# Re-plan of the recurrence's PSUM pools (chain double-buffered, tail output sharing the prep pool), with retuned stream delays and fill balance

A Trainium2 kernel in Tile, reviewed for correctness before it was run.

## The reference

~~~python
import math
import jax, jax.numpy as jnp
from jax import lax
import numpy as np
D_MODEL = 1024
BATCH = 1
SEQ = 1024
DEPTH = 1
DEC_BATCH = 8
DEC_SEQ = 16
PAST_LEN = 256
CHUNK = 64
HEAD_DIM = 64
N_HEADS_A = D_MODEL // HEAD_DIM
WIDTH_A = N_HEADS_A * HEAD_DIM
DECAY_LORA = 64
ICLR_LORA = 64
WIDTH_B = D_MODEL
CONV_W = 3
PLE_DIM = 256
EPS = 1e-6
GN_EPS = 64e-5
DECAY_SCALE = math.exp(-0.5)
SHIFT_COLS = 3 * WIDTH_A + DECAY_LORA + ICLR_LORA + WIDTH_A
CONV_COLS = 4 * WIDTH_B
GATE_COLS = 2 * D_MODEL
IN_COLS = SHIFT_COLS + CONV_COLS + GATE_COLS
kernel_name = "rwkv7_shortconv_gated_merge_stream_step"
def rmsnorm(x, g):
    xf = x.astype(jnp.float32)
    y = xf * lax.rsqrt(jnp.mean(xf * xf, axis=-1, keepdims=True) + EPS)
    return (y * g.astype(jnp.float32)).astype(x.dtype)
def wkv7_scan(S0, r, w, kh, a, v, kt):
    def step(S, inp):
        r_t, w_t, kh_t, a_t, v_t, kt_t = inp
        sa = jnp.einsum('bhvk,bhk->bhv', S, kh_t)
        S = (S * w_t[:, :, None, :]
             - sa[..., None] * (a_t * kh_t)[:, :, None, :]
             + v_t[..., None] * kt_t[:, :, None, :])
        y_t = jnp.einsum('bhvk,bhk->bhv', S, r_t)
        return S, y_t
    xs = (jnp.moveaxis(r, 1, 0), jnp.moveaxis(w, 1, 0), jnp.moveaxis(kh, 1, 0),
          jnp.moveaxis(a, 1, 0), jnp.moveaxis(v, 1, 0), jnp.moveaxis(kt, 1, 0))
    S, ys = lax.scan(step, S0, xs)
    return jnp.moveaxis(ys, 0, 1), S
def hybrid_layer(x, p, wkv0, shift0, conv0, g_norm, w_in, mu_shift, w_decay0, w_decay2,
                 w_iclr0, w_iclr2, k_removal, k_replace, r_bonus, gn_w, gn_b, conv_w,
                 w_o_a, w_o_b, w_out, g_ple, w_ple_gate, w_ple):
    B_, T, _ = x.shape
    f32 = jnp.float32
    h = rmsnorm(x, g_norm)
    proj = h @ w_in
    pa = proj[..., :SHIFT_COLS]
    pb = proj[..., SHIFT_COLS:SHIFT_COLS + CONV_COLS]
    pg = proj[..., SHIFT_COLS + CONV_COLS:]
    pa_prev = jnp.concatenate([shift0[:, None, :].astype(pa.dtype), pa[:, :-1]], axis=1)
    pa_mix = pa + mu_shift * (pa_prev - pa)
    new_shift = pa[:, -1]
    r, k, v, w_lr, a_lr, z_a = jnp.split(
        pa_mix, [WIDTH_A, 2 * WIDTH_A, 3 * WIDTH_A, 3 * WIDTH_A + DECAY_LORA,
                 3 * WIDTH_A + DECAY_LORA + ICLR_LORA], axis=-1)
    r, k, v = r.astype(f32), k.astype(f32), v.astype(f32)
    d = w_decay0.astype(f32) + jnp.tanh(w_lr.astype(f32)) @ w_decay2.astype(f32)
    w = jnp.exp(-DECAY_SCALE * jax.nn.sigmoid(d))
    a = jax.nn.sigmoid(w_iclr0.astype(f32) + a_lr.astype(f32) @ w_iclr2.astype(f32))
    kappa = k * k_removal.astype(f32)
    kt = k * (1.0 + (a - 1.0) * k_replace.astype(f32))
    hs = (B_, T, N_HEADS_A, HEAD_DIM)
    r_h, w_h, a_h, v_h, kt_h = (t.reshape(hs) for t in (r, w, a, v, kt))
    kap_h = kappa.reshape(hs)
    kh_h = kap_h / jnp.maximum(jnp.linalg.norm(kap_h, axis=-1, keepdims=True), 1e-12)
    y, S = wkv7_scan(wkv0.astype(f32), r_h, w_h, kh_h, a_h, v_h, kt_h)
    mu = jnp.mean(y, axis=-1, keepdims=True)
    var = jnp.mean(jnp.square(y - mu), axis=-1, keepdims=True)
    yn = ((y - mu) * lax.rsqrt(var + GN_EPS)).reshape(B_, T, WIDTH_A)
    yn = yn * gn_w.astype(f32) + gn_b.astype(f32)
    bonus = jnp.sum(r_h * kt_h * r_bonus.astype(f32), axis=-1, keepdims=True) * v_h
    o_a = (yn + bonus.reshape(B_, T, WIDTH_A)).astype(x.dtype) * jax.nn.silu(z_a)
    out_a = o_a @ w_o_a
    gb, gc, xb, z_b = jnp.split(pb, 4, axis=-1)
    u = gc * xb
    u_pad = jnp.concatenate([conv0.astype(u.dtype), u], axis=1)
    cv = sum(conv_w[j] * u_pad[:, j:j + T] for j in range(CONV_W))
    new_conv = u_pad[:, -(CONV_W - 1):]
    out_b = (gb * cv * jax.nn.silu(z_b)) @ w_o_b
    g_a, g_b = jnp.split(jax.nn.sigmoid(pg), 2, axis=-1)
    x = x + (g_a * out_a + g_b * out_b) @ w_out
    x = x + jax.nn.sigmoid(rmsnorm(x, g_ple) @ w_ple_gate) * (p @ w_ple)
    return x, S.astype(x.dtype), new_shift, new_conv
def setup_inputs(seed: int = 0) -> dict:
    key = jax.random.key(seed)
    ks = jax.random.split(key, 32)
    nrm = lambda k, s, sc=1.0: jax.random.normal(k, s, jnp.float32) * sc
    L = DEPTH
    return {
        "x_prompt": nrm(ks[0], (BATCH, SEQ, D_MODEL)),
        "x_sample": nrm(ks[1], (DEC_BATCH, DEC_SEQ, D_MODEL)),
        "state_wkv": nrm(ks[2], (L, DEC_BATCH, N_HEADS_A, HEAD_DIM, HEAD_DIM), 0.5),
        "state_shift": nrm(ks[3], (L, DEC_BATCH, SHIFT_COLS)),
        "state_conv": nrm(ks[4], (L, DEC_BATCH, CONV_W - 1, WIDTH_B)),
        "p_prompt": nrm(ks[5], (L, BATCH, SEQ, PLE_DIM)),
        "p_sample": nrm(ks[6], (L, DEC_BATCH, DEC_SEQ, PLE_DIM)),
        "g_norm": 1.0 + nrm(ks[7], (L, D_MODEL), 0.02),
        "w_in": nrm(ks[8], (L, D_MODEL, IN_COLS), D_MODEL ** -0.5),
        "mu_shift": jax.random.uniform(ks[9], (L, SHIFT_COLS), jnp.float32),
        "w_decay0": jax.random.uniform(ks[10], (L, WIDTH_A), jnp.float32, -2.0, 2.0),
        "w_decay2": nrm(ks[11], (L, DECAY_LORA, WIDTH_A), 0.3 * DECAY_LORA ** -0.5),
        "w_iclr0": nrm(ks[12], (L, WIDTH_A), 0.1),
        "w_iclr2": nrm(ks[13], (L, ICLR_LORA, WIDTH_A), 0.3 * ICLR_LORA ** -0.5),
        "k_removal": 0.85 + nrm(ks[14], (L, WIDTH_A), 0.02),
        "k_replace": 1.0 + nrm(ks[15], (L, WIDTH_A), 0.02),
        "r_bonus": nrm(ks[16], (L, N_HEADS_A, HEAD_DIM), 0.1),
        "gn_w": 1.0 + nrm(ks[17], (L, WIDTH_A), 0.02),
        "gn_b": nrm(ks[18], (L, WIDTH_A), 0.01),
        "conv_w": nrm(ks[19], (L, CONV_W, WIDTH_B), CONV_W ** -0.5),
        "w_o_a": nrm(ks[20], (L, WIDTH_A, D_MODEL), WIDTH_A ** -0.5),
        "w_o_b": nrm(ks[21], (L, WIDTH_B, D_MODEL), WIDTH_B ** -0.5),
        "w_out": nrm(ks[22], (L, D_MODEL, D_MODEL), D_MODEL ** -0.5),
        "g_ple": 1.0 + nrm(ks[23], (L, D_MODEL), 0.02),
        "w_ple_gate": nrm(ks[24], (L, D_MODEL, D_MODEL), D_MODEL ** -0.5),
        "w_ple": nrm(ks[25], (L, PLE_DIM, D_MODEL), PLE_DIM ** -0.5),
        "g_final": 1.0 + nrm(ks[26], (D_MODEL,), 0.02),
    }
def reference(x_prompt, x_sample, state_wkv, state_shift, state_conv, p_prompt, p_sample,
              g_norm, w_in, mu_shift, w_decay0, w_decay2, w_iclr0, w_iclr2, k_removal,
              k_replace, r_bonus, gn_w, gn_b, conv_w, w_o_a, w_o_b, w_out, g_ple,
              w_ple_gate, w_ple, g_final):
    Bp = x_prompt.shape[0]
    xp, xs = x_prompt, x_sample
    wkv_p, shift_p, conv_p, wkv_s, shift_s, conv_s = [], [], [], [], [], []
    for i in range(DEPTH):
        params = (g_norm[i], w_in[i], mu_shift[i], w_decay0[i], w_decay2[i], w_iclr0[i],
                  w_iclr2[i], k_removal[i], k_replace[i], r_bonus[i], gn_w[i], gn_b[i],
                  conv_w[i], w_o_a[i], w_o_b[i], w_out[i], g_ple[i], w_ple_gate[i], w_ple[i])
        wkv0 = jnp.zeros((Bp, N_HEADS_A, HEAD_DIM, HEAD_DIM), jnp.float32)
        shift0 = jnp.zeros((Bp, SHIFT_COLS), xp.dtype)
        conv0 = jnp.zeros((Bp, CONV_W - 1, WIDTH_B), xp.dtype)
        xp, s1, s2, s3 = hybrid_layer(xp, p_prompt[i], wkv0, shift0, conv0, *params)
        wkv_p.append(s1); shift_p.append(s2); conv_p.append(s3)
        xs, t1, t2, t3 = hybrid_layer(xs, p_sample[i], state_wkv[i], state_shift[i],
                                      state_conv[i], *params)
        wkv_s.append(t1); shift_s.append(t2); conv_s.append(t3)
    y_prompt = rmsnorm(xp, g_final)
    y_sample = rmsnorm(xs, g_final)
    return (y_prompt, y_sample,
            jnp.stack(wkv_p), jnp.stack(shift_p), jnp.stack(conv_p),
            jnp.stack(wkv_s), jnp.stack(shift_s), jnp.stack(conv_s))
_first_inputs = setup_inputs
def setup_inputs(seed=0):
    import zlib
    import numpy as np
    out = dict(_first_inputs(seed))
    spreads = {}
    factors = {}
    for name, (base, spread) in spreads.items():
        noise = np.random.default_rng([zlib.crc32(name.encode()), seed]).standard_normal(out[name].shape)
        drawn = base * np.exp(spread * noise) if base else spread * noise
        out[name] = __import__('jax').numpy.asarray(drawn.astype(out[name].dtype))
    for name, factor in factors.items():
        out[name] = (out[name] * factor).astype(out[name].dtype)
    return out
_narrow_inputs = setup_inputs
def setup_inputs(seed=0):
    out = dict(_narrow_inputs(seed))
    wider = {'k_removal': 12.0,
     'k_replace': 3.11,
     'gn_w': 12.0,
     'gn_b': 12.0,
     'g_ple': 12.0,
     'g_final': 3.15}
    for name, times in wider.items():
        mean = out[name].mean()
        out[name] = (mean + times * (out[name] - mean)).astype(out[name].dtype)
    return out
_drawn_inputs = setup_inputs
def setup_inputs(seed=0):
    import zlib
    import numpy as np
    out = dict(_drawn_inputs(seed))
    spreads = {}
    factors = {}
    for name, (base, spread) in spreads.items():
        noise = np.random.default_rng([zlib.crc32(name.encode()), seed]).standard_normal(out[name].shape)
        drawn = base * np.exp(spread * noise) if base else spread * noise
        out[name] = __import__('jax').numpy.asarray(drawn.astype(out[name].dtype))
    for name, factor in factors.items():
        out[name] = (out[name] * factor).astype(out[name].dtype)
    return out
~~~

## The kernel before

This version passed the check below.

Parts that the change does not touch are left out, as marked.

~~~python
import math
from contextlib import ExitStack
import numpy as np
import concourse.bass as bass
import concourse.tile as tile
from concourse import mybir
F32 = mybir.dt.float32
F16 = mybir.dt.float16
F32R = mybir.dt.float32r
I32 = mybir.dt.int32
AF = mybir.ActivationFunctionType
ALU = mybir.AluOpType
AX = mybir.AxisListType
PSUM = bass.MemoryType.PSUM
D = 1024
KT = 8
NTOK = 1152
BLOCKS = [(0, 512), (1024, 128), (512, 512)]
BL3 = [(0, 384), (384, 384), (768, 384)]
RN = 512
RBUF = RN + 8
WS = 256.0
IWS = 1.0 / WS
EPS = 1e-6
GN_EPS = 64e-5
CDEC = math.exp(-0.5)
T_R, T_K, T_V, T_L, T_ZA, T_B, T_C, T_XB, T_ZB, T_GA, T_GB = 0, 8, 16, 24, 25, 33, 41, 49, 57, 65, 73
PN = {}
# ... lines 29 to 33 left out
NPAR = _off
CPK = (("onesb", 128), ("seq4", 4))
CPH = (("sm_p", 256), ("sm_s", 256), ("lv", 384), ("lvt", 384), ("i64", 64), ("scan", 512), ("scan_s", 128))
DENSE, MORE = "dense", "more"
def constants():
# ... lines 39 to 42 left out
    same = ii // 16 == tt // 16
    for nm, ok in (("sm_p", same | True), ("sm_s", same)):
        st, inc = (ii < tt) & ok, (ii <= tt) & ok
        c[nm] = np.concatenate([inc, st, st, inc], 1)
# ... lines 47 to 55 left out
def build(nc, tc, I, O):
    with ExitStack() as top:
        _build(nc, tc, I, O, top)
def _build(nc, tc, I, O, top):
    V, A, G, PE, SP = nc.vector, nc.scalar, nc.gpsimd, nc.tensor, nc.sync
    pe = [0.0, None]
    def cols(x):
        return math.prod(x.shape[1:])
    def spent(lhsT, rhs, f32):
# ... lines 65 to 67 left out
        if mode != (128, 128):
            t /= 2
        if mode != pe[1] and pe[1] is not None:
            t += 100
        pe[1] = mode
        pe[0] += t / 1000
    def mm(out, lhsT, rhs, start, stop):
        spent(lhsT, rhs, lhsT.dtype == F32)
        PE.matmul(out, lhsT, rhs, start=start, stop=stop)
    def tr(out, in_, ident_):
        pe[0] += 0.14
        PE.transpose(out, in_, ident_)
    const = top.enter_context(tc.tile_pool(name="const", bufs=1))
    dram = top.enter_context(tc.tile_pool(name="dram", bufs=1, space=bass.MemoryType.DRAM))
    small = top.enter_context(tc.tile_pool(name="small", bufs=2))
    psd = top.enter_context(tc.tile_pool(name="psd", bufs=2, space=PSUM))
    psp = top.enter_context(tc.tile_pool(name="psp", bufs=2, space=PSUM))
    psa = top.enter_context(tc.tile_pool(name="psa", bufs=2, space=PSUM))
    psc = top.enter_context(tc.tile_pool(name="psc", bufs=1, space=PSUM))
    psy = top.enter_context(tc.tile_pool(name="psy", bufs=1, space=PSUM))
    ident = const.tile([128, 128], F32, tag="ident", name="ident")
    SP.dma_start(ident, I["c_ident"])
    par = const.tile([128, NPAR], F32, tag="par", name="par")
    SP.dma_start(par, I["params"])
    ones1 = const.tile([128, 1], F32, tag="ones1", name="ones1")
    V.memset(ones1, 1.0)
# ... lines 94 to 96 left out
    mum = const.tile([128, 33], F32, tag="mum", name="mum")
    V.tensor_scalar(out=mum, in0=par[:, 0:33], scalar1=-IWS, scalar2=IWS, op0=ALU.mult, op1=ALU.add)
    zmu = const.tile([128, 2, 8], F32, tag="zmu", name="zmu")
    V.tensor_scalar(out=zmu[:, 0, :], in0=par[:, T_ZA:T_ZA + 8], scalar1=0.5, scalar2=None, op0=ALU.mult)
    V.tensor_scalar(out=zmu[:, 1, :], in0=mum[:, T_ZA:T_ZA + 8], scalar1=0.5, scalar2=None, op0=ALU.mult)
    half = const.tile([128, 4, 8], F32, tag="half", name="half")
# ... lines 103 to 106 left out
    def rsqrt(x, n, tag):
        y = small.tile([128, n], F32, tag="nr" + tag, name="nr" + tag)
        a = small.tile([128, n], F32, tag="na" + tag, name="na" + tag)
# ... lines 110 to 116 left out
    def load_w(src, nm):
        wpool, WR = wcur
        st = wpool.tile([128, KT, 128], F32, tag="wst", name="wst" + nm, bufs=2)
        SP.dma_start(st, src)
        hi = wpool.tile([128, KT, 128], F16, tag="whi", name="whi" + nm, bufs=WR)
        lo = wpool.tile([128, KT, 128], F16, tag="wlo", name="wlo" + nm, bufs=WR)
        A.activation(hi, st, AF.Copy, scale=WS)
        V.scalar_tensor_tensor(out=lo, in0=st, scalar=WS, in1=hi, op0=ALU.mult, op1=ALU.subtract)
        return hi, lo
    wcur = [None, 6]
    hpool = top.enter_context(tc.tile_pool(name="hpool", bufs=1))
    hx = hpool.tile([128, KT, NTOK], F32, tag="hx", name="hx")
# ... lines 129 to 132 left out
    def dense_parts(w, blk, nm):
        n = blk[1]
        hi, lo = w
        for k in range(KT):
            yield DENSE if k == 0 else MORE
            if k == 0:
                ps = psd.tile([128, 512], F32, tag="d", name="d" + nm)
# ... lines 140 to 150 left out
    C = {}
    packs = []
    for nm_, names, t in (("cpk", CPK, F32), ("cph", CPH, F16)):
        w = sum(w for _, w in names)
        packs.append(const.tile([128, w], t, tag=nm_, name=nm_))
# ... lines 156 to 161 left out
    shs = const.tile([128, 33, 8], F32, tag="shs", name="shs")
    sho = const.tile([128, 33, 9], F32, tag="sho", name="sho")
    cvs = const.tile([128, 8, 8, 2], F32, tag="cvs", name="cvs")
    cvo = const.tile([128, 8, 9, 2], F32, tag="cvo", name="cvo")
# ... lines 166 to 170 left out
    oa_d = dram.tile([8, 128, NTOK], F32, tag="oa_d", name="oa_d")
    ob_d = dram.tile([8, 128, NTOK], F32, tag="ob_d", name="ob_d")
    rk = ExitStack()
    wk = rk.enter_context(tc.tile_pool(name="wkv", bufs=2))
    cvp = rk.enter_context(tc.tile_pool(name="cvp", bufs=1))
    wcur[0] = rk.enter_context(tc.tile_pool(name="wpool", bufs=2))
    st_ = rk.enter_context(tc.tile_pool(name="stg", bufs=1))
    def tt(pool, tag, nm, bufs, n=RBUF):
        return pool.tile([128, n], F32, tag=tag, name=nm, bufs=bufs)
# ... lines 180 to 200 left out
    TA = 9
    def rstd_rows(pool, ptag, ss, nt, tag):
        ms = small.tile([128, 4], F32, tag="ms" + tag, name="ms" + tag)
        V.tensor_scalar(out=ms[:, :nt], in0=ss, scalar1=1.0 / D, scalar2=EPS, op0=ALU.mult, op1=ALU.add)
        rs = rsqrt(ms[:, :nt], nt, tag)
        pr = pool.tile([128, 512], F32, tag=ptag, name="pr" + tag)
# ... lines 207 to 209 left out
    lrd = st_.tile([128, NTOK], F16, tag="lrd", name="lrd")
    lra = st_.tile([128, NTOK], F16, tag="lra", name="lra")
    xts = {}
    def xload(i):
        tag = "cu" if i == 3 else "cv"
        xts[i] = cvp.tile([128, 1028 + 144] if tag == "cu" else [128, NTOK], F32, tag=tag, name=f"xt{i}",
                          bufs=1 if tag == "cu" else 3)[:, :D]
        SP.dma_start(xts[i], I["x"][i])
    def prologue(bi):
        o, n = blk = BLOCKS[bi]
        for t0 in range(0, n // 128, 2):
            tn = min(2, n // 128 - t0)
            ms = small.tile([128, 2], F32, tag="msx", name=f"msx{bi}_{t0}")
            xs = []
            for i in range(tn):
# ... lines 225 to 228 left out
                jk = cvp.tile([128, D], F16, tag="tb", name=f"jk{ti}", bufs=1)
# ... lines 230 to 235 left out
            for k0 in range(0, KT, 2):
                ps = psp.tile([128, 2, 256], F32, tag="p", name=f"px{bi}_{t0}_{k0}")
# ... lines 238 to 240 left out
                for k in range(2):
                    hi, lo = (hT(k0 + k, blk, w)[:, sl] for w in range(2))
                    A.activation(hi, ps[:, k, :tn * 128], AF.Copy, scale=P("gn", k0 + k))
                    V.scalar_tensor_tensor(out=lo, in0=ps[:, k, :tn * 128], scalar=P("gn", k0 + k), in1=hi,
                                           op0=ALU.mult, op1=ALU.subtract)
    def lora_in(bi):
# ... lines 247 to 250 left out
        A.activation(lm[0:64], lm[0:64], AF.Tanh)
        A.activation(lrd[0:64, o:o + n], lm[0:64], AF.Copy)
        A.activation(lra[64:128, o:o + n], lm[64:128], AF.Copy)
        V.tensor_tensor(out=lrd[64:128, o:o + n], in0=lm[0:64], in1=lrd[0:64, o:o + n], op=ALU.subtract)
        V.tensor_tensor(out=lra[0:64, o:o + n], in0=lm[64:128], in1=lra[64:128, o:o + n], op=ALU.subtract)
    sbd = [wk.tile([128, 128], F32, tag=f"sbd{i}", name=f"sbd{i}", bufs=1) for i in range(3)]
    for t in sbd:
        G.memset(t, 0.0)
    bd = {n: wk.tile([128, 8, 128], F16, tag="bd" + n, name="bd" + n, bufs=1) for n in ("mh", "ml", "tn", "gt")}
    for t in bd.values():
        G.memset(t, 0.0)
    xsz = [wk.tile([128, 128], F32, tag=f"xs{e}", name=f"xs{e}", bufs=1) for e in range(2)]
# ... lines 263 to 266 left out
    def load_pair(j):
        s = St()
        s.w = [load_w(I["w_in"][t + j], f"p{j}_{t}") for t in (T_K, T_R, T_V, T_ZA)]
        lw = st_.tile([128, 2, 128], F32, tag="lw", name=f"lw{j}", bufs=1)
# ... lines 271 to 273 left out
        s.lwh = st_.tile([128, 2, 128], F16, tag="lwh", name=f"lwh{j}", bufs=2)
        s.lwl = st_.tile([128, 2, 128], F16, tag="lwl", name=f"lwl{j}", bufs=2)
        A.activation(s.lwh, lw, AF.Copy, scale=WS)
        V.scalar_tensor_tensor(out=s.lwl, in0=lw, scalar=WS, in1=s.lwh, op0=ALU.mult, op1=ALU.subtract)
        s.sst = wk.tile([128, 8, 64], F32, tag="sst", name=f"sst{j}", bufs=1)
        SP.dma_start(s.sst, I["wkv"][j])
        return s
    HS = (slice(0, 64), slice(64, 128))
    def prep(f):
        j, g = f.j, f.g
        if j not in pairs:
            pairs[j] = load_pair(j)
        f.s = s = pairs[j]
        blk = o, n = f.blk
        smp, nch, npr, nm = f.smp, f.nch, f.npr, f.nm
        th = []
        for q, hb in (("d", 0), ("a", 1)):
            yield 0.0
            ps = psa.tile([128, 512], F32, tag="a", name="lo" + q + nm)
            lr = (lrd, lra)[hb]
            mm(ps[:, :n], s.lwh[:, hb, :], lr[:, o:o + n], start=True, stop=False)
            mm(ps[:, :n], s.lwl[:, hb, :], lr[:, o:o + n], start=False, stop=True)
            t = tt(st_, "ta", "th" + q + nm, TA)[:, :n]
            A.activation(t, ps[:, :n], AF.Tanh, scale=0.5 * IWS, bias=half[:, hb, j:j + 1])
            th.append(t)
        thd, tha = th
# ... lines 300 to 306 left out
        seg = lambda x: x.rearrange("p (c t) -> p c t", t=sl)
        A.activation(pb[:, :, 1:], seg(cum), AF.Exp, scale=-0.5 * CDEC)
        pt = small.tile([128, 8], F32, tag="pt", name="pt" + nm)
        G.tensor_copy(pt.unsqueeze(2)[:, :ns, :], pb[:, :, sl:sl + 1])
        pi = tt(st_, "ta", "pi" + nm, TA)[:, :n]
        A.activation(pi, cum, AF.Exp, scale=0.5 * CDEC)
        m = {}
        for q, t, w in (("k", T_K, 0), ("r", T_R, 1), ("v", T_V, 2), ("z", T_ZA, 3)):
            ps = yield from dense_parts(s.w[w], blk, q + nm)
            x = tt(st_, "ta", q + nm, TA)[:, :n]
            if q == "z":
                mixed(ps, t + j, blk, x, zmu[:, 0, j:j + 1], zmu[:, 1, j:j + 1], q + nm)
            else:
                mixed(ps, t + j, blk, x, P("mu", t + j), mum[:, t + j:t + j + 1], q + nm)
            m[q] = x
            if q == "r":
                x = m["k"]
                yield 0.0
                sq = tt(st_, "ta", "sq" + nm, TA)[:, :n]
                A.activation(sq, x, AF.Square, scale=P("krem", j))
                pss = psa.tile([128, 512], F32, tag="a", name="pss" + nm)
                for i in range(npr):
                    mm(pss[:, 2 * i:2 * i + 2], sq[:, i * 128:(i + 1) * 128], onesb[:, 0:128:64], start=True, stop=True)
                ssm = small.tile([128, 8], F32, tag="ssm", name="ssm" + nm)
                V.tensor_scalar(out=ssm[:, :2 * npr], in0=pss[:, :2 * npr], scalar1=1e-24, scalar2=None, op0=ALU.max)
                rn = rsqrt(ssm[:, :2 * npr], 2 * npr, "k%d" % npr)
            if q != "v":
                continue
            k, r, v = (m[q] for q in "krv")
            yield from keys(f, k, r, v, rn, tha, pb, pi)
        z = m["z"]
        thz = tt(st_, "ta", "thz" + nm, TA)[:, :n]
        A.activation(thz, z, AF.Tanh)
        f.zs = tt(wk, "zs", "zs" + nm, 2, RN)[:, :n]
        V.scalar_tensor_tensor(out=f.zs, in0=thz, scalar=1.0, in1=z, op0=ALU.add, op1=ALU.mult)
        f.pt = pt
    def keys(f, k, r, v, rn, tha, pb, pi):
        j = f.j
        blk = o, n = f.blk
        smp, nch, npr, nm = f.smp, f.nch, f.npr, f.nm
        yield 2.5
        prn = psa.tile([128, 512], F32, tag="a", name="prn" + nm)
        rnb = tt(st_, "ta", "rnb" + nm, TA)[:, :n]
        A.activation(rnb.rearrange("p (q t) -> p q t", t=64), rn.unsqueeze(2).to_broadcast([128, 2 * npr, 64]), AF.Copy)
        for i in range(npr):
            tr(prn[:, i * 128:(i + 1) * 128], rnb[:, i * 128:(i + 1) * 128], ident)
        kh = tt(st_, "ta", "kh" + nm, TA)[:, :n]
# ... lines 354 to 359 left out
        ar = wk.tile([128, nch, 2, 64], F32, tag="ar", name="ar" + nm, bufs=2)
        kb = wk.tile([128, npr, 4, 64], F32, tag="kb", name="kb" + nm, bufs=1)
# ... lines 362 to 381 left out
        vu = f.vu = wk.tile([128, nch, 128], F32, tag="vu", name="vu" + nm, bufs=2)
        vu4 = f.vu4 = vu.rearrange("p (c e) f -> p c e f", e=2)
        yield 1.0
        pv = psa.tile([128, 512], F32, tag="a", name="pv" + nm)
        for i in range(npr):
            tr(pv[:, i * 128:(i + 1) * 128], v[:, i * 128:(i + 1) * 128], ident)
        pv3 = pv[:, :n].rearrange("p (c f) -> p c f", f=128)
        A.activation(vu4[0:64, :, 0, :], pv3[0:64], AF.Copy)
        A.activation(vu4[64:128, :, 1, :], pv3[64:128], AF.Copy)
        yield 4.0
        psb = psa.tile([128, 512], F32, tag="a", name="psb" + nm)
        mm(psb[:, :n], onesb, rkt, start=True, stop=True)
        f.bv = tt(wk, "bv", "bv" + nm, 2, RN)[:, :n]
        V.tensor_tensor(out=f.bv, in0=v, in1=psb[:, :n], op=ALU.mult)
        f.ar, f.kb = ar, kb
    def inverse(f):
        smp, nch, npr, nm = f.smp, f.nch, f.npr, f.nm
        vu, vu4, ar, kb = f.vu, f.vu4, f.ar, f.kb
        kbt = f.kbt = wk.tile([128, nch, 128], F32, tag="kbt", name="kbt" + nm, bufs=2)
        for c0 in range(0, nch, 4):
            yield 0.0
            pk = psp.tile([128, 512], F32, tag="p", name=f"pk{nm}_{c0}")
            cn = min(4, nch - c0)
            for c in range(c0, c0 + cn):
                tr(pk[:, (c - c0) * 128:(c - c0 + 1) * 128],
                   kb[:, c // 2, 2 * (c % 2):2 * (c % 2) + 2, :].rearrange("p a b -> p (a b)"), ident)
            A.activation(kbt[:, c0:c0 + cn, :].rearrange("p c f -> p (c f)"), pk[:, :cn * 128], AF.Copy)
        scx = wk.tile([128, 2, npr, 2, 64], F32, tag="scx", name="scx" + nm, bufs=1)
        scy = f.scy = wk.tile([128, 2, npr, 2, 64], F32, tag="scy", name="scy" + nm, bufs=2)
        np2 = min(2, npr)
        msk = sm_s if smp else sm_p
        for p0 in range(0, npr, 2):
            yield 2.5 if p0 else 1.0
            pss = [psp.tile([128, 2, 2, 128], F32, tag="p", name=f"psc{nm}_{p0}{h}")[:, :np2] for h in range(2)]
            for p in range(np2):
                for e in range(2):
                    for x in range(2):
                        for h, H in enumerate(HS):
                            mm(pss[h][HS[x], p, e, :], kb[H, p0 + p, 2 * e + x, :],
                               ar[H, 2 * (p0 + p) + e].rearrange("p a b -> p (a b)"), start=True, stop=True)
            for h in range(2):
                pf4 = pss[h].rearrange("p c e (x t) -> p c (e x) t", x=2)
                V.tensor_tensor(out=scx[:, h, p0:p0 + np2], in0=pf4[:, :, 1:3, :],
                                in1=msk[:, 64:128].unsqueeze(1).unsqueeze(1).to_broadcast([128, np2, 2, 64]), op=ALU.mult)
                V.tensor_tensor(out=scy[:, h, p0:p0 + np2], in0=pf4[:, :, 0:4:3, :],
                                in1=msk[:, 0:64].unsqueeze(1).unsqueeze(1).to_broadcast([128, np2, 2, 64]), op=ALU.mult)
        nu = 2 * npr
        W = nu * 64
        def t16(tag, nm_, bufs):
            return wk.tile([128, nu, 64], F16, tag=tag, name=tag + nm_ + nm, bufs=bufs)
        HB = (slice(0, 64), slice(64, 128))
        Mh, Ml, Tb, Gb = (bd[n][:, :nu, :] for n in ("mh", "ml", "tn", "gt"))
        for e, R in ((0, HB[1]), (1, HB[0])):
            src = scx[R, :, :, e, :]
            u4 = lambda x: x[R, :, R].rearrange("p (c h) t -> p h c t", h=2)
            A.activation(u4(Mh), src, AF.Copy)
            V.tensor_tensor(out=u4(Ml), in0=src, in1=u4(Mh), op=ALU.subtract)
        bc = lambda x: x.unsqueeze(1).to_broadcast([128, nu, 64])
# ... lines 440 to 442 left out
        V.tensor_tensor(out=Tn, in0=bc(i64h), in1=Tn, op=ALU.subtract)
        def units(ps, lhs, rhs, start=True, stop=True):
            for u in range(nu):
                mm(ps[:, u, :], lhs[:, u, :], rhs[:, u, :] if len(rhs.shape) == 3 else rhs, start=start, stop=stop)
        def spread(dst, src):
            V.tensor_copy(dst[HB[0], :, HB[0]], src[HB[0]])
            V.tensor_copy(dst[HB[1], :, HB[1]], src[HB[1]])
        def pst(nm_):
            return psp.tile([128, 8, 64], F32, tag="p", name=nm_ + nm)[:, :nu, :]
        spread(Tb, Tn)
        yield 6.0
        ps = pst("itt")
        units(ps, Tb, i64h)
        A.activation(Tt, ps, AF.Copy)
        nlev = 4 if smp else 6
        U16 = mybir.dt.uint16
        for b in range(1, nlev):
            yield 1.5
            pg = pst(f"ig{b}")
            units(pg, Mh, Tt)
            Gt = t16("gt", f"{b}", 2)
            A.activation(Gt, pg, AF.Copy, scale=-1.0)
            yield 1.5
            p1 = pst(f"i1{b}")
            units(p1, Tb, Gt)
            for R in HB:
                A.activation(Gb[R, :, R], pg[R], AF.Copy, scale=-1.0)
            V.copy_predicated(out=Tt, mask=bc(lvt[:, b, :]).bitcast(U16), data=p1)
            yield 1.5
            p2 = pst(f"i2{b}")
            units(p2, Gb, Tn)
# ... lines 474 to 477 left out
        V.tensor_tensor(out=iT, in0=bc(i64h), in1=Tt, op=ALU.subtract)
        yield 1.5
        pe_ = pst("ie")
        for u in range(nu):
            mm(pe_[:, u, :], Mh[:, u, :], Tt[:, u, :], start=True, stop=False)
            mm(pe_[:, u, :], Ml[:, u, :], Tt[:, u, :], start=False, stop=True)
        for R in HB:
            V.tensor_tensor(out=Gb[R, :, R], in0=iT[R], in1=pe_[R], op=ALU.subtract)
        yield 2.0
        pf = pst("if")
        units(pf, Gb, Tn)
        tm = f.tm = wk.tile([128, nu, 64], F32, tag="tm", name="tm" + nm, bufs=2)
        V.tensor_tensor(out=tm, in0=Tn, in1=pf, op=ALU.add)
        yield 0.0
        x0p = pst("x0")
        for p in range(npr):
            for h, H in enumerate(HS):
                for e in range(2):
                    mm(x0p[HS[1 - e], h * npr + p, :], scx[HS[e], h, p, e, :], vu[HS[e], 2 * p + e, H],
                       start=True, stop=True)
        x04 = x0p.rearrange("p (h c) v -> p c h v", h=2)
        for e in range(2):
            A.activation(vu4[HS[1 - e], :, e, :].rearrange("p c (h v) -> p c h v", h=2), x04[HS[1 - e]], AF.Copy)
    def chain(f):
        j, s = f.j, f.s
        blk = o, n = f.blk
        smp, nch, npr, nm = f.smp, f.nch, f.npr, f.nm
        vu, ar, kbt, tm, pt = f.vu, f.ar, f.kbt, f.tm, f.pt
        yst = f.yst = tt(wk, "yst", "yst" + nm, 2, RN)[:, :n].rearrange("p (c f) -> p c f", f=128)
        if not smp:
# ... lines 508 to 510 left out
        else:
            sst = s.sst
            yield 0.0
            pa = psc.tile([128, 8, 2, 16], F32, tag="c", name="pa" + nm)
            for q in range(8):
                for h, H in enumerate(HS):
                    mm(pa[H, q], sst[H, q, :], ar[H, q // 4, :, (q % 4) * 16:(q % 4) * 16 + 16], start=True, stop=True)
            xa = wk.tile([128, 2, 2, 4, 16], F32, tag="xa", name="xa" + nm, bufs=1)
            for c in range(2):
                A.activation(xa[:, c].rearrange("p a s t -> p s a t"), pa[:, 4 * c:4 * c + 4], AF.Copy)
        for c in range(nch):
            yield 1.8
            p, e = c // 2, c % 2
            Uh, Vh = HS[1 - e], HS[e]
            pc = psc.tile([128, 512], F32, tag="c", name=f"c{nm}_{c}")
            if not smp:
                S, S2 = sbd[s.S], sbd[(s.S + 1) % 3]
                s.S = (s.S + 1) % 3
                Spt = wk.tile([128, 128], F32, tag="Spt", name=f"Spt{nm}_{c}", bufs=2)
                A.activation(Spt, S, AF.Copy, scale=pt[:, c:c + 1])
                mm(pc[:, 0:128], ar[:, c].rearrange("p a b -> p (a b)"), S, start=True, stop=True)
            else:
                tr(pc[:, 0:128], xa[:, c].rearrange("p a s t -> p (a s t)"), ident)
            xs = xsz[e]
            V.tensor_tensor(out=xs[Uh, :], in0=pc[Uh, 0:128], in1=vu[Uh, c, :], op=ALU.add)
            A.activation(yst[Vh, p, :], pc[Vh, 0:128], AF.Copy)
            yield 1.3
            mm(pc[:, 128:256], tm[:, 2 * p:2 * p + 2, :].rearrange("p a b -> p (a b)"), xs, start=True, stop=True)
            for h, H in enumerate(HS):
                A.activation(vu[Uh, c, H], pc[H, 128 + h * 64:192 + h * 64], AF.Copy, scale=-1.0)
            if not smp:
                yield 1.3
                mm(pc[:, 256:384], kbt[:, c, :], vu[:, c, :], start=True, stop=True)
                for h, H in enumerate(HS):
                    V.scalar_tensor_tensor(out=S2[H, H], in0=pc[H, 256 + h * 64:320 + h * 64], scalar=pt[H, c:c + 1],
                                           in1=Spt[H, H], op0=ALU.mult, op1=ALU.add)
        f.st = s.S if not smp else None
    def tail(f):
        j, s = f.j, f.s
        blk = o, n = f.blk
        smp, nch, npr, nm = f.smp, f.nch, f.npr, f.nm
        nu = 2 * npr
        W = nu * 64
        vu, kbt, pt, scy, yst, bv, zs = f.vu, f.kbt, f.pt, f.scy, f.yst, f.bv, f.zs
        yield 1.0
        yps = psy.tile([128, 4, 2, 64], F32, tag="y", name="y" + nm)[:, :npr]
        for p in range(npr):
            for h, H in enumerate(HS):
                for e in range(2):
                    mm(yps[HS[e], p, h, :], scy[:, h, p, e, :], vu[:, 2 * p + e, H], start=True, stop=True)
        if o + n == 1024:
            for h, H in enumerate(HS):
                SP.dma_start(O["wkv_p"][j, H], sbd[f.st][H, H])
        if smp:
            sst = s.sst
            sso = tt(wk, "ty", "sso" + nm, 3, RN).rearrange("p (s v) -> p s v", v=64)
            for c in range(2):
                vux = tt(wk, "ty", f"vux{nm}_{c}", 3, RN).rearrange("p (s v) -> p s v", v=128)
                G.tensor_tensor(out=vux, in0=vu[:, c, :].unsqueeze(1).to_broadcast([128, 4, 128]),
                                in1=seq4.unsqueeze(2).to_broadcast([128, 4, 128]), op=ALU.mult)
                yield 1.5
                pS = psc.tile([128, 4, 64], F32, tag="c", name=f"pS{nm}_{c}")
                for h, H in enumerate(HS):
                    mm(pS[H], kbt[:, c, H], vux[:, :, H], start=True, stop=True)
                V.tensor_tensor(out=sso[:, 4 * c:4 * c + 4, :], in0=sst[:, 4 * c:4 * c + 4, :], in1=pS, op=ALU.add)
            V.tensor_tensor(out=sso, in0=sso, in1=pt.unsqueeze(2).to_broadcast([128, 8, 64]), op=ALU.mult)
            SP.dma_start(O["wkv_s"][j], sso)
        yw = yps.rearrange("p c h v -> p (c h) v")
        y = tt(wk, "ty", "yc" + nm, 3, RN)[:, :W].rearrange("p (u v) -> p u v", v=64)
        ysm = small.tile([128, 8], F32, tag="ysm", name="ysm" + nm)[:, :nu]
# ... lines 581 to 587 left out
        yvr = small.tile([128, 8], F32, tag="yvr", name="yvr" + nm)[:, :nu]
        V.tensor_reduce(out=yvr, in_=y2, op=ALU.add, axis=AX.X)
        V.tensor_scalar(out=yvr, in0=yvr, scalar1=1.0 / 64, scalar2=GN_EPS, op0=ALU.mult, op1=ALU.add)
        yrs = rsqrt(yvr, nu, "y%d" % nu)
        V.tensor_tensor(out=y, in0=y, in1=bcu(yrs), op=ALU.mult)
        yf = y.rearrange("p u v -> p (u v)")
        yield 8.0
        py = psy.tile([128, 512], F32, tag="y", name="py" + nm)
        for i in range(npr):
            tr(py[:, i * 128:(i + 1) * 128], yf[:, i * 128:(i + 1) * 128], ident)
        oa = tt(wk, "ty", "oa" + nm, 3, RN)[:, :n]
        V.scalar_tensor_tensor(out=oa, in0=py[:, :n], scalar=P("gnw", j), in1=bv, op0=ALU.mult, op1=ALU.add)
        V.scalar_tensor_tensor(out=oa, in0=oa, scalar=P("gnb", j), in1=zs, op0=ALU.add, op1=ALU.mult)
        SP.dma_start(oa_d[j, :, o:o + n], oa)
    def conv(j):
        nm = f"{j}"
        cs = cvp.tile([128, NTOK], F32, tag="cv", name="cs" + nm, bufs=3)
        w = load_w(I["w_in"][T_C + j], f"C{j}")
        for o, n in BLOCKS:
            ps = yield from dense_parts(w, (o, n), f"C{nm}_{o}")
            A.activation(cs[:, o:o + n], ps, AF.Copy, scale=IWS * IWS)
        u = cvp.tile([128, 1028 + 144], F32, tag="cu", name="u" + nm, bufs=1)
        u3 = u[:, 1028:].rearrange("p (s t) -> p s t", t=18)
        s3 = lambda x: x.rearrange("p (s t) -> p s t", t=16)
        cv = cvp.tile([128, NTOK], F32, tag="cv", name="cv" + nm, bufs=3)
# ... lines 613 to 615 left out
        for o, n in BLOCKS:
            ps = yield from dense_parts(w, (o, n), f"x{nm}_{o}")
            if o < 1024:
                V.tensor_tensor(out=u[:, o + 2:o + n + 2], in0=cs[:, o:o + n], in1=ps, op=ALU.mult)
# ... lines 620 to 623 left out
            else:
# ... lines 625 to 627 left out
                G.tensor_copy(cvo[:, j, 1:9, :], u3[:, :, 16:18])
            A.activation(cvw, tap[0], AF.Copy, scale=P("c0", j))
            V.scalar_tensor_tensor(out=cvw, in0=tap[1], scalar=P("c1", j), in1=cvw, op0=ALU.mult, op1=ALU.add)
            V.scalar_tensor_tensor(out=cvw, in0=tap[2], scalar=P("c2", j), in1=cvw, op0=ALU.mult, op1=ALU.add)
        zs = cvp.tile([128, NTOK], F32, tag="cv", name="zb" + nm, bufs=3)
        w = load_w(I["w_in"][T_ZB + j], f"Z{j}")
        for o, n in BLOCKS:
            ps = yield from dense_parts(w, (o, n), f"zb{nm}_{o}")
            th = tt(cvp, "tb", f"thb{nm}_{o}", 1, 512)[:, :n]
            A.activation(th, ps, AF.Tanh, scale=0.5 * IWS)
            V.scalar_tensor_tensor(out=zs[:, o:o + n], in0=th, scalar=1.0, in1=ps, op0=ALU.add, op1=ALU.mult)
            G.tensor_tensor(out=zs[:, o:o + n], in0=zs[:, o:o + n], in1=cv[:, o:o + n], op=ALU.mult)
        w = load_w(I["w_in"][T_B + j], f"B{j}")
        for o, n in BLOCKS:
            ps = yield from dense_parts(w, (o, n), f"B{nm}_{o}")
            V.scalar_tensor_tensor(out=zs[:, o:o + n], in0=ps, scalar=0.5 * IWS * IWS, in1=zs[:, o:o + n],
                                   op0=ALU.mult, op1=ALU.mult)
# ... lines 645 to 647 left out
    for j in range(8):
        for g in range(3):
            f = St()
            f.j, f.g, f.blk = j, g, BLOCKS[g]
            f.smp, f.nch, f.npr, f.nm = f.blk[0] == 1024, f.blk[1] // 64, f.blk[1] // 128, f"{j}_{g}"
            steps.append(f)
    for i in range(4):
# ... lines 655 to 664 left out
    class Stream:
        def __init__(self, kind):
            self.kind, self.at, self.gen, self.next, self.ready, self.cost = kind, 0, None, None, 0.0, 0.0
            self.total = 8 if kind is conv else len(steps)
        def step(self):
            t = pe[0]
            try:
                x = next(self.gen)
            except StopIteration:
                self.gen, x = None, None
                self.at += 1
            self.cost += pe[0] - t
            self.next = x
            self.ready = pe[0] + (x if isinstance(x, float) else 0.0)
        def fill(self):
            return self.next in (DENSE, MORE)
    S_chain, S_tail, S_inv, S_prep, S_conv = every = [Stream(k) for k in (chain, tail, inverse, prep, conv)]
    may = {S_chain: lambda i: S_inv.at > i and S_tail.at >= i - 1,
           S_tail: lambda i: S_chain.at > i,
           S_inv: lambda i: S_prep.at > i and S_chain.at >= i - 1,
           S_prep: lambda i: S_chain.at >= i - 2 and S_inv.at >= i - 1,
           S_conv: lambda i: True}
    CONV_US, REC_US = 8 * 46.1, 8 * 91.0
    def go():
        while True:
            for x in every:
                if x.gen is None and x.at < x.total and may[x](x.at):
                    x.gen = x.kind(x.at if x is S_conv else steps[x.at])
                    x.step()
            live = [x for x in every if x.gen is not None]
            if not live:
                return
            ready = [x for x in live if not x.fill() and x.ready <= pe[0]]
            if ready:
                ready[0].step()
                continue
            more = [x for x in live if x.next == MORE]
            fills = more or [x for x in live if x.next == DENSE]
            if fills:
                behind = S_conv.cost / CONV_US < sum(x.cost for x in every[:4]) / REC_US
                fills.sort(key=lambda x: (x is S_conv) != behind)
                fills[0].step()
                continue
            pe[0] = min(x.ready for x in live)
    with tc.manual_schedule(engines={mybir.EngineType.PE}):
        go()
    SP.dma_start(O["shift"], sho)
    SP.dma_start(O["conv"], cvo)
    rk.close()
    ow = top.enter_context(tc.tile_pool(name="ow", bufs=1, side="right"))
    mr = top.enter_context(tc.tile_pool(name="mr", bufs=1, side="right"))
    oo = top.enter_context(tc.tile_pool(name="oo", bufs=1))
    op = top.enter_context(tc.tile_pool(name="op", bufs=1))
    wcur[:] = [ow, 2]
    ms = [mr.tile([128, NTOK], F32, tag=f"ms{j}", name=f"ms{j}") for j in range(KT)]
    def split_r(dst_hi, dst_lo, src, scale=1.0):
        A.activation(dst_hi, src, AF.Copy, scale=scale)
        if scale == 1.0:
            V.tensor_tensor(out=dst_lo, in0=src, in1=dst_hi.bitcast(F32), op=ALU.subtract)
        else:
            V.scalar_tensor_tensor(out=dst_lo, in0=src, scalar=scale, in1=dst_hi.bitcast(F32),
                                   op0=ALU.mult, op1=ALU.subtract)
    def load_wr(src, nm, scale=1.0):
        st = ow.tile([128, KT, 128], F32, tag="wst", name="wst" + nm, bufs=2)
        SP.dma_start(st, src)
        wh = op.tile([128, KT, 128], F32R, tag="woh", name="woh" + nm, bufs=2)
        wl_ = op.tile([128, KT, 128], F32R, tag="wol", name="wol" + nm, bufs=2)
        split_r(wh, wl_, st, scale)
        return wh, wl_
    def load_o(src, k, nm):
        h_ = oo.tile([128, NTOK], F32R, tag=f"oh{k}", name=f"oh{nm}")
        l_ = oo.tile([128, NTOK], F32R, tag=f"ol{k}", name=f"ol{nm}")
        for o, n in BL3:
            st = op.tile([128, 384], F32, tag="ost", name=f"ost{nm}_{o}", bufs=3)
# ... lines 739 to 741 left out
    def dense_r(w, src, blk, nm):
        o, n = blk
        wh, wl_ = w
        ps = psp.tile([128, 512], F32, tag="p", name=nm)[:, :n]
        for k in range(KT):
            h_, l_ = src[k]
            mm(ps, wh[:, k, :], h_[:, o:o + n], start=(k == 0), stop=False)
            mm(ps, wh[:, k, :], l_[:, o:o + n], start=False, stop=False)
            mm(ps, wl_[:, k, :], h_[:, o:o + n], start=False, stop=(k == KT - 1))
        return ps
    def gate(dst, t, nm):
        w = load_w(I["w_in"][t], "g" + nm)
        for o, n in BLOCKS:
            A.activation(dst[:, o:o + n], dense(w, (o, n), f"g{nm}_{o}"), AF.Tanh, scale=0.5 * IWS)
    obs = []
    for j in range(KT):
# ... lines 758 to 768 left out
    def gate_a(j):
        gts[j] = op.tile([128, NTOK], F32, tag="gt", name=f"gt{j}", bufs=2)
# ... lines 771 to 786 left out
    for k in range(KT):
        mss.append((oo.tile([128, NTOK], F32R, tag=f"oh{k}", name=f"mh{k}"),
                    oo.tile([128, NTOK], F32R, tag=f"ol{k}", name=f"ml{k}")))
# ... lines 790 to 794 left out
    def square(j, blk, acc, nm):
        o, n = blk
        if acc is None:
            acc = ow.tile([128, 384], F32, tag="whi" if nm[1] in "01" else "wlo", name="acc" + nm, bufs=2)[:, :n]
            A.activation(acc, ms[j][:, o:o + n], AF.Square)
        else:
            sq = op.tile([128, 384], F32, tag="ost", name=f"sq{nm}_{j}", bufs=3)[:, :n]
# ... lines 802 to 804 left out
    pgx = hpool.tile([128, 2 * KT * (D + 128)], F16, tag="hx", name="pg")
    pg = pgx[:, :2 * KT * D].rearrange("p (a k d) -> p a k d", a=2, k=KT)
    xn0 = pgx[:, 2 * KT * D:].rearrange("p (k a t) -> p k a t", a=2, k=KT)
    gps = small.tile([128, 8], F32, tag="gps", name="gps", bufs=1)
# ... lines 809 to 811 left out
    def out_load(j):
        wos[j] = load_wr(I["w_out"][j], f"c{j}", 0.5)
        xrs[j] = op.tile([128, NTOK], F32, tag="gt", name=f"xr{j}", bufs=2)
        SP.dma_start(xrs[j], I["xT"][:, j, :])
        st = ow.tile([128, D], F32, tag="wst", name=f"wstg{j}", bufs=2)
# ... lines 817 to 832 left out
    def ple_load():
        for k in range(2):
            st = ow.tile([128, D], F32, tag="wst", name=f"wstp{k}", bufs=2)
            SP.dma_start(st, I["w_ple"][:, k])
            h_ = op.tile([128, D], F32R, tag="woh", name=f"plh{k}", bufs=2)
            l_ = op.tile([128, D], F32R, tag="wol", name=f"pll{k}", bufs=2)
            split_r(h_, l_, st)
            plw.append((h_, l_))
    def norm(pool, ptag, acc, n, nm):
        nt = n // 128
        pss = pool.tile([128, 512], F32, tag=ptag, name="pss" + nm)
# ... lines 844 to 848 left out
    def pre_norm(bi):
# ... lines 850 to 852 left out
        for k in range(KT):
            hf = op.tile([128, 384], F32, tag="ost", name=f"hf4{bi}_{k}", bufs=3)[:, :n]
# ... lines 855 to 857 left out
            else:
                x = oo.tile([128, 2, 384], F16, tag=("oh", "ol")[bi % 2] + str(k), name=f"xn{bi}_{k}")
# ... lines 860 to 862 left out
    def pt_load(bi):
        o, n = B4[bi]
        pth = op.tile([128, 2, 384], F32R, tag="gt", name=f"pth{bi}", bufs=2)
        ptl = op.tile([128, 2, 384], F32R, tag="gt", name=f"ptl{bi}", bufs=2)
        for k in range(2):
            st = op.tile([128, 384], F32, tag="ost", name=f"ptst{bi}_{k}", bufs=3)[:, :n]
# ... lines 869 to 872 left out
    def gates(bi, js):
        o, n = B4[bi]
        xs, (pth, ptl) = xns[bi], ptb[bi]
        for j in js:
            J = slice(j * 128, j * 128 + 128)
            ps = psd.tile([128, 512], F32, tag="d", name=f"pg{bi}_{j}")[:, :n]
# ... lines 879 to 882 left out
            pp = psp.tile([128, 512], F32, tag="p", name=f"ple{bi}_{j}")[:, :n]
# ... lines 884 to 887 left out
            th = ow.tile([128, 384], F32, tag="wst", name=f"th4{bi}_{j}", bufs=2)[:, :n]
# ... lines 889 to 920 left out
OUTS = {
# ... lines 922 to 962 left out
def kernel(**inputs):
# ... lines 964 to 967 left out
    I = {k: nc.dram_tensor("i_" + k, v.shape, mybir.dt.from_np(v.dtype), kind="ExternalInput").ap()
         for k, v in arr.items()}
    O = {k: nc.dram_tensor("o_" + k, s, mybir.dt.from_np(np.dtype(d)), kind="ExternalOutput").ap()
# ... lines 971 to 976 left out
~~~

## The change

The change gives the sequential state chain two PSUM banks, so the second and third matmuls of a chunk get their own tile `pu` and the first tile `pc` can be released early. The bank budget stays at eight: the tail's `yps` and `py` move from their own one-bank pool into `psa`, which prep already uses. The `yield` delays that model engine latency on the PE timeline are raised. Filling work is now balanced between conv and prep alone, with conv kept slightly behind, and a print reports the modelled costs.

~~~diff
--- before.py
+++ after.py
@@ -82,10 +82,9 @@
     small = top.enter_context(tc.tile_pool(name="small", bufs=2))
     psd = top.enter_context(tc.tile_pool(name="psd", bufs=2, space=PSUM))
     psp = top.enter_context(tc.tile_pool(name="psp", bufs=2, space=PSUM))
     psa = top.enter_context(tc.tile_pool(name="psa", bufs=2, space=PSUM))
-    psc = top.enter_context(tc.tile_pool(name="psc", bufs=1, space=PSUM))
-    psy = top.enter_context(tc.tile_pool(name="psy", bufs=1, space=PSUM))
+    psc = top.enter_context(tc.tile_pool(name="psc", bufs=2, space=PSUM))
     ident = const.tile([128, 128], F32, tag="ident", name="ident")
     SP.dma_start(ident, I["c_ident"])
     par = const.tile([128, NPAR], F32, tag="par", name="par")
     SP.dma_start(par, I["params"])
@@ -287,9 +286,9 @@
         blk = o, n = f.blk
         smp, nch, npr, nm = f.smp, f.nch, f.npr, f.nm
         th = []
         for q, hb in (("d", 0), ("a", 1)):
-            yield 0.0
+            yield 2.0 * hb
             ps = psa.tile([128, 512], F32, tag="a", name="lo" + q + nm)
             lr = (lrd, lra)[hb]
             mm(ps[:, :n], s.lwh[:, hb, :], lr[:, o:o + n], start=True, stop=False)
             mm(ps[:, :n], s.lwl[:, hb, :], lr[:, o:o + n], start=False, stop=True)
@@ -320,9 +319,9 @@
                 mixed(ps, t + j, blk, x, P("mu", t + j), mum[:, t + j:t + j + 1], q + nm)
             m[q] = x
             if q == "r":
                 x = m["k"]
-                yield 0.0
+                yield 4.0
                 sq = tt(st_, "ta", "sq" + nm, TA)[:, :n]
                 A.activation(sq, x, AF.Square, scale=P("krem", j))
                 pss = psa.tile([128, 512], F32, tag="a", name="pss" + nm)
                 for i in range(npr):
@@ -343,9 +342,9 @@
     def keys(f, k, r, v, rn, tha, pb, pi):
         j = f.j
         blk = o, n = f.blk
         smp, nch, npr, nm = f.smp, f.nch, f.npr, f.nm
-        yield 2.5
+        yield 5.0
         prn = psa.tile([128, 512], F32, tag="a", name="prn" + nm)
         rnb = tt(st_, "ta", "rnb" + nm, TA)[:, :n]
         A.activation(rnb.rearrange("p (q t) -> p q t", t=64), rn.unsqueeze(2).to_broadcast([128, 2 * npr, 64]), AF.Copy)
         for i in range(npr):
@@ -449,9 +448,9 @@
             V.tensor_copy(dst[HB[1], :, HB[1]], src[HB[1]])
         def pst(nm_):
             return psp.tile([128, 8, 64], F32, tag="p", name=nm_ + nm)[:, :nu, :]
         spread(Tb, Tn)
-        yield 6.0
+        yield 9.0
         ps = pst("itt")
         units(ps, Tb, i64h)
         A.activation(Tt, ps, AF.Copy)
         nlev = 4 if smp else 6
@@ -482,9 +481,9 @@
             mm(pe_[:, u, :], Mh[:, u, :], Tt[:, u, :], start=True, stop=False)
             mm(pe_[:, u, :], Ml[:, u, :], Tt[:, u, :], start=False, stop=True)
         for R in HB:
             V.tensor_tensor(out=Gb[R, :, R], in0=iT[R], in1=pe_[R], op=ALU.subtract)
-        yield 2.0
+        yield 3.8
         pf = pst("if")
         units(pf, Gb, Tn)
         tm = f.tm = wk.tile([128, nu, 64], F32, tag="tm", name="tm" + nm, bufs=2)
         V.tensor_tensor(out=tm, in0=Tn, in1=pf, op=ALU.add)
@@ -518,9 +517,9 @@
             xa = wk.tile([128, 2, 2, 4, 16], F32, tag="xa", name="xa" + nm, bufs=1)
             for c in range(2):
                 A.activation(xa[:, c].rearrange("p a s t -> p s a t"), pa[:, 4 * c:4 * c + 4], AF.Copy)
         for c in range(nch):
-            yield 1.8
+            yield 2.0
             p, e = c // 2, c % 2
             Uh, Vh = HS[1 - e], HS[e]
             pc = psc.tile([128, 512], F32, tag="c", name=f"c{nm}_{c}")
             if not smp:
@@ -533,17 +532,18 @@
                 tr(pc[:, 0:128], xa[:, c].rearrange("p a s t -> p (a s t)"), ident)
             xs = xsz[e]
             V.tensor_tensor(out=xs[Uh, :], in0=pc[Uh, 0:128], in1=vu[Uh, c, :], op=ALU.add)
             A.activation(yst[Vh, p, :], pc[Vh, 0:128], AF.Copy)
-            yield 1.3
-            mm(pc[:, 128:256], tm[:, 2 * p:2 * p + 2, :].rearrange("p a b -> p (a b)"), xs, start=True, stop=True)
+            yield 1.6
+            pu = psc.tile([128, 512], F32, tag="c", name=f"u{nm}_{c}")
+            mm(pu[:, 0:128], tm[:, 2 * p:2 * p + 2, :].rearrange("p a b -> p (a b)"), xs, start=True, stop=True)
             for h, H in enumerate(HS):
-                A.activation(vu[Uh, c, H], pc[H, 128 + h * 64:192 + h * 64], AF.Copy, scale=-1.0)
+                A.activation(vu[Uh, c, H], pu[H, H], AF.Copy, scale=-1.0)
             if not smp:
-                yield 1.3
-                mm(pc[:, 256:384], kbt[:, c, :], vu[:, c, :], start=True, stop=True)
+                yield 1.6
+                mm(pu[:, 128:256], kbt[:, c, :], vu[:, c, :], start=True, stop=True)
                 for h, H in enumerate(HS):
-                    V.scalar_tensor_tensor(out=S2[H, H], in0=pc[H, 256 + h * 64:320 + h * 64], scalar=pt[H, c:c + 1],
+                    V.scalar_tensor_tensor(out=S2[H, H], in0=pu[H, 128 + h * 64:192 + h * 64], scalar=pt[H, c:c + 1],
                                            in1=Spt[H, H], op0=ALU.mult, op1=ALU.add)
         f.st = s.S if not smp else None
     def tail(f):
         j, s = f.j, f.s
@@ -552,9 +552,9 @@
         nu = 2 * npr
         W = nu * 64
         vu, kbt, pt, scy, yst, bv, zs = f.vu, f.kbt, f.pt, f.scy, f.yst, f.bv, f.zs
         yield 1.0
-        yps = psy.tile([128, 4, 2, 64], F32, tag="y", name="y" + nm)[:, :npr]
+        yps = psa.tile([128, 4, 2, 64], F32, tag="a", name="y" + nm)[:, :npr]
         for p in range(npr):
             for h, H in enumerate(HS):
                 for e in range(2):
                     mm(yps[HS[e], p, h, :], scy[:, h, p, e, :], vu[:, 2 * p + e, H], start=True, stop=True)
@@ -591,9 +591,9 @@
         yrs = rsqrt(yvr, nu, "y%d" % nu)
         V.tensor_tensor(out=y, in0=y, in1=bcu(yrs), op=ALU.mult)
         yf = y.rearrange("p u v -> p (u v)")
         yield 8.0
-        py = psy.tile([128, 512], F32, tag="y", name="py" + nm)
+        py = psa.tile([128, 512], F32, tag="a", name="py" + nm)
         for i in range(npr):
             tr(py[:, i * 128:(i + 1) * 128], yf[:, i * 128:(i + 1) * 128], ident)
         oa = tt(wk, "ty", "oa" + nm, 3, RN)[:, :n]
         V.scalar_tensor_tensor(out=oa, in0=py[:, :n], scalar=P("gnw", j), in1=bv, op0=ALU.mult, op1=ALU.add)
@@ -683,9 +683,9 @@
            S_tail: lambda i: S_chain.at > i,
            S_inv: lambda i: S_prep.at > i and S_chain.at >= i - 1,
            S_prep: lambda i: S_chain.at >= i - 2 and S_inv.at >= i - 1,
            S_conv: lambda i: True}
-    CONV_US, REC_US = 8 * 46.1, 8 * 91.0
+    CONV_US, PREP_US, LEAD = 8 * 46.4, 8 * 56.2, 0.84
     def go():
         while True:
             for x in every:
                 if x.gen is None and x.at < x.total and may[x](x.at):
@@ -700,15 +700,16 @@
                 continue
             more = [x for x in live if x.next == MORE]
             fills = more or [x for x in live if x.next == DENSE]
             if fills:
-                behind = S_conv.cost / CONV_US < sum(x.cost for x in every[:4]) / REC_US
+                behind = S_conv.cost / CONV_US < LEAD * S_prep.cost / PREP_US
                 fills.sort(key=lambda x: (x is S_conv) != behind)
                 fills[0].step()
                 continue
             pe[0] = min(x.ready for x in live)
     with tc.manual_schedule(engines={mybir.EngineType.PE}):
         go()
+    print([(x.kind.__name__, x.cost, x.at) for x in every], pe)
     SP.dma_start(O["shift"], sho)
     SP.dma_start(O["conv"], cvo)
     rk.close()
     ow = top.enter_context(tc.tile_pool(name="ow", bufs=1, side="right"))
~~~

## The check

The check is the build for the chip, then a run in the instruction-level simulator with its race detector on. The run must end, and the outputs must be finite and agree with the reference within bounds. The ways it can end:

A. it passes
B. a data race: two accesses to the same memory (SBUF, PSUM or DRAM) that nothing orders, a PSUM bank conflict among them
C. a semaphore race: a wait that different increments can meet, or an increment or clear that is not ordered with a wait and can change what the wait sees
D. deadlock or hang: instructions wait on each other for ever, whether the build finds the cycle, the simulator stops, or the run times out
E. NaN or inf turns up in an output or on the way
F. wrong values: finite, but they differ from the reference by more than the check allows
G. a read of memory that was never written or still holds another tile's data, or an access out of bounds
H. the build refuses the kernel: no space, an operand or instruction that the hardware rules do not allow, or a check of the builder such as low-precision accumulation
I. the chip stops the program with an error

## The review, before the run

**Bank budget.** It was psd 2 + psp 2 + psa 2 + psc 1 + psy 1 = 8. It is now 2 + 2 + 2 + 2 = 8, so it fits. Both uses of `psy` in the visible code are replaced.

**Chain indices.** `pu[H, H]` selects partitions H and columns h*64 to h*64+64 of `pu[:, 0:128]`, the old 128-offset region. `pu[H, 128 + h * 64:192 + h * 64]` matches `pu[:, 128:256]`. Each matmul is a single `start=True, stop=True` group. Clearing the written-bits of the bank therefore harms no partial sum.

**psc slots.** `pc` is read out before the next yield. `pu` lives across one yield. The tail's `pS` is written and read within one segment. At most two are live, so this is safe. Tile orders the bank accesses.

**Balance rule.** `behind` only sorts `fills`, so the loop always makes progress. The print is harmless.

**psa slots: the place of least trust.** PE order is fixed by `tc.manual_schedule`, so a PE write that waits for a slot stops every later PE instruction. `psa` has two slots, now shared by prep (`lo`, `pss`, `prn`, `pv`, `psb`) and the tail (`yps`, `py`).

A slot is free only once its reader has run, and two of prep's readers write scarce SBUF tiles:

- `pv` of step i is drained by `A.activation(vu4[0:64, :, 0, :], ...)` into `vu`, which has `bufs=2`. While `vu` of steps i-2 and i-1 are live, this copy waits. `vu` of i-2 is released only after tail i-2's `mm(yps[...], scy..., vu...)`.
- `psb` of step i is drained into `f.bv`, tag "bv", 2 buffers. `bv` of i-2 is released only by the `oa` instruction at the end of tail i-2.

If `pv` and `psb` of prep i precede `yps` of tail i-2 on PE, both psa slots are held by tiles waiting on that tail. `yps` then waits for a psa slot, which closes a cycle. Formerly `yps` and `py` had `psy`, so the tail could always run and release them.

**Do the gates forbid that order?** `S_prep: S_chain.at >= i - 2 and S_inv.at >= i - 1` asks only that chain i-3 and inverse i-2 are done. Chain i-2 has the same inverse condition, so prep i may run beside chain i-2. Tail i-2 starts only when chain i-2 ends.

Take step 4, the 128-token block of pair 1:

- Prep 4 and chain 2 both become eligible around the end of inverse 2.
- Chain 2 has 8 chunks, each with yields 2.0 + 1.6 + 1.6 = 5.2, so over 41.6 µs before PE work.
- Prep 4's visible delays up to `psb` are about 2 + 4 + 5 + 1 + 4 = 16 µs, plus short 128-column denses, so roughly 20 to 30 µs.
- Even if prep 3 finishes somewhat late, `pv` and `psb` of step 4 are emitted well before `yps` of step 2.

At that point `vu` and `bv` of steps 2 and 3 occupy both buffers of each tag. The wait cycle is: `yps` 2 needs a psa slot, held by `pv` 4 and `psb` 4. `pv` 4 needs a `vu` slot, which needs `yps` 2. `psb` 4 needs a `bv` slot, which needs the end of tail 2. Prep 2 against tail 0 has the same shape with a narrower margin.

Reordering ACT or VectorE work cannot break this cycle. The longer chain delays widen the window. Slot deadlocks are found at build.

**Other classes.** Data and semaphore races: Tile generates the waits. Numerics: the arithmetic is unchanged. Uninitialised reads: every PSUM region read is written first. A stray use of `psy` in omitted lines would be a build error, but is unlikely.

Chances: A 11, B 1, C 1, D 82, E 0, F 1, G 1, H 3, I 0.

Forecast: D

## The result

The version deadlocked.

~~~text
DeadlockException: Deadlock detected!
Tile sst1_2423 (needed by I-2424, InstDMACopy from kernel.py::278) is waiting for a slot of tag 'sst' of pool 'wkv' (bufs=1); all of that tag's slots are held by sst0_294.
Tile lw4_9612 (needed by I-9613, InstDMACopy from kernel.py::272) is waiting for a slot of tag 'lw' of pool 'stg' (bufs=1); all of that tag's slots are held by lw3_7202.
Tile lwh3_7207 (needed by I-7209, InstActivation from kernel.py::275) is waiting for a slot of tag 'lwh' of pool 'stg' (bufs=2); all of that tag's slots are held by lwh1_2419, lwh2_4805.
Tile u3_4488 (needed by I-4490, InstMemset from kernel.py::613) is waiting for a slot of tag 'cu' of pool 'cvp' (bufs=1); all of that tag's slots are held by u2_3121.
Tile vu0_2_2195 (needed by I-2223, InstActivation from kernel.py::388) is waiting for a slot of tag 'vu' of pool 'wkv' (bufs=2); all of that tag's slots are held by vu0_0_868, vu0_1_1382.
Tile bv0_2_2282 (needed by I-2283, InstTensorTensor from kernel.py::394) is waiting for a slot of tag 'bv' of pool 'wkv' (bufs=2); all of that tag's slots are held by bv0_0_927, bv0_1_1470.
Tile whiX2_3127 (needed by I-3129, InstActivation from kernel.py::122) is waiting for a slot of tag 'whi' of pool 'wpool' (bufs=6); all of that tag's slots are held by whiB1_2308, whiC2_2856, whip1_0_2398, whip1_16_2404, whip1_25_2410, whip1_8_2392.
Tile zs0_2_2354 (needed by I-2355, InstTensorScalarPtr from kernel.py::340) is waiting for a slot of tag 'zs' of pool 'wkv' (bufs=2); all of that tag's slots are held by zs0_0_982, zs0_1_1549.
Tile wstB2_3846 (needed by I-3847, InstDMACopy from kernel.py::119) is waiting for a slot of tag 'wst' of pool 'wpool' (bufs=2); all of that tag's slots are held by wstX2_3125, wstZ2_3551.
Tile y0_0_2451 (needed by I-2452, InstMatmult from kernel.py::76) is waiting for a slot of tag 'a' of pool 'psa' (bufs=2); all of that tag's slots are held by psb0_2_2280, pv0_2_2218.
If the tiles on a line above must be live at the same time, raise bufs= for their tag or give some of them another tag.
  line 973, in kernel: with tile.TileContext(nc) as tc:
~~~

## Why

**The fault.** The change moves the tail's `yps` and `py` out of `psy` and into `psa`, tag `"a"`, which has two slots and already serves prep. The suffix of each name is `f"{j}_{g}"`, so `0_0`, `0_1` and `0_2` are steps 0, 1 and 2, all of pair 0.

**Code order.** The numbers in the tile names are taken here as order of creation.
- `vu0_0_868`, `bv0_0_927`, `vu0_1_1382` and `bv0_1_1470` come first. They fill both slots of `vu` and of `bv`.
- Prep of step 2 follows with `vu0_2_2195`, `pv0_2_2218`, `psb0_2_2280`, `bv0_2_2282` and `zs0_2_2354`.
- The pair-1 weights such as `whip1_8_2392` and `lwh1_2419` follow. `load_pair(1)` runs in prep of step 3, so prep of step 2 had been traced to its end.
- Only then comes `y0_0_2451`, the `yps` of tail 0.

**The cycle.**
1. I-2452, the first matmul into `y0_0`, needs a slot of `"a"`. Both are held by the earlier `pv0_2` and `psb0_2`.
2. `pv0_2` is released by its copies into `vu0_2`, which wait for a `vu` slot. The older of the two holders, `vu0_0`, is last read by tail 0's `mm(yps[HS[e], p, h, :], scy[:, h, p, e, :], vu[:, 2 * p + e, H], ...)`.
3. `psb0_2` is released by the multiply into `bv0_2`, which waits for a `bv` slot. `bv0_0` is read by tail 0's `oa`, which lies after `yps`.

So the later `y0_0` waits for the earlier `pv0_2` and `psb0_2`, and they wait for the matmuls into `y0_0` and for work behind them.

**Why the gates allow it.** For step 2, `S_chain.at >= i - 2 and S_inv.at >= i - 1` asks only that inverse 0 is done. Prep 2 may then run beside chain 0, while tail 0 needs `S_chain.at > i`. In the version before, `y0_0` had the `psy` bank to itself and needed nothing from prep 2.

**The other lines of the message.** `zs0_2` waits on `zs0_0`, which `oa` also frees. `sst1` waits on `sst0`, which tail 1 still reads. The weight, `lwh`, `lw`, `wst` and `cu` waits fit a PE stopped at I-2452, but they are not needed for the cycle.

**What has nothing to do with it.** The `pu` split, the print and the `psc` tiles are not in the message. `psc` matters only because its second bank was paid for with `psy`. The raised delays and the new `behind` rule move the order of emission. Whether the old values would also have put prep 2 ahead of tail 0 is not shown.

**Repair.** None is shown. A small one is one more gate, not run:

`S_prep: lambda i: S_chain.at >= i - 2 and S_inv.at >= i - 1 and S_tail.at >= i - 1,`

Tail i-2, with its `yps`, `py` and `oa`, then stands in the code before any `psa` tile of prep i. The `vu` and `bv` slots that prep i takes over from step i-2 then no longer wait for a `psa` tile that comes after `pv` and `psb` of prep i. By this reading the cycle above is gone, at the price of less overlap between prep and chain.

The other way, also not run, is to restore `psy` and `psc` with `bufs=1` each and the single `pc` tile per chunk. The message's advice to raise `bufs=` cannot be followed for `psa` without taking a bank from another pool: eight banks are already in use. For `vu` and `bv`, the SBUF room is not shown.

**Not settled.** Whether another cycle lies behind this one, and what either repair costs in time.

## On a chip

The build stops, so nothing reaches a chip. If the same order were built with these slot waits, the engines would wait on each other for ever; the Trainium skill's "Debugging Trainium Hangs" names an unsatisfiable set of dependencies or semaphore waits as a cause of kernel hangs. No run on a chip is shown.

## The review in hindsight

The review was right. The deciding step was to ask what each reader of a `psa` tile must write into: `pv` drains into `vu` and `psb` into `bv`, both with two buffers that only a tail releases. It then found that `S_prep`'s gate asks only for chain i-3 and inverse i-2, and for no tail. The message shows that same cycle.

One limit is the choice of the worked example. It took step 4 against tail 2 and left the pair that failed to "Prep 2 against tail 0 has the same shape with a narrower margin." The deadlock came at that earlier pair. The same delays apply there: step 0 has `nch` 8, so chain 0 has modelled delays of 8 × 5.2 = 41.6 µs. Prep 2's denses are 512 columns wide against 128 for prep 4, so the margin is narrower, as the review said. Prep 2 becomes eligible when inverse 0 ends, just as chain 0 does, if prep 1 is done.

The review also leaned on the fixed PE order: "a PE write that waits for a slot stops every later PE instruction." The core cycle does not need it. The `psa` holders are first written earlier in the code than `y0_0`, and their release depends on `y0_0`, whatever else the PE could run.

## What to carry to other kernels

When a PSUM tile moves into a pool that another stage uses, list the readers of that stage's tiles and the slots those readers need in order to write. If such a slot is freed only by the stage that moved in, the pool's slots can close a cycle, even though the bank count still fits. Then check whether the scheduler's gates force the freeing stage to come first in code order; here the gates on the chain and the inverse did not.
